# A change to a kernel

A Trainium2 kernel in Tile. Each change is traced through the code before it is run; then its result is given, and at the end why.

## The inputs

From the reference program:

~~~python
D_MODEL = 1024
BATCH = 1
SEQ = 1024
DEPTH = 2
CTX_LEN = 256
GRID_W = 64
NA_HEADS = 4
NA_HEAD_DIM = 64
NA_WIN_ROWS = 8
NA_WIN_COLS = 16
NA_QBLOCK_COLS = 16
NA_KBLOCK_COLS = 32
MLA_HEADS = 4
MLA_NOPE_DIM = 64
MLA_ROPE_DIM = 32
MLA_V_DIM = 64
MLA_Q_RANK = 256
MLA_KV_RANK = 128
MLA_QBLOCK = 128
CM_GROUPS = 4
CM_GROUP_DIM = 64
CM_CHUNK = 128
SC_WIDTH = 256
SC_TAPS = 3
NA_WIDTH = NA_HEADS * NA_HEAD_DIM
MLA_WIDTH = MLA_HEADS * MLA_V_DIM
CM_WIDTH = CM_GROUPS * CM_GROUP_DIM
D_MIX = NA_WIDTH + MLA_WIDTH + CM_WIDTH + SC_WIDTH
IN_SIZES = (NA_WIDTH, NA_WIDTH, NA_WIDTH, NA_WIDTH,
            MLA_Q_RANK, MLA_KV_RANK, MLA_ROPE_DIM, MLA_WIDTH,
            CM_WIDTH, CM_WIDTH, CM_WIDTH,
            SC_WIDTH, SC_WIDTH, SC_WIDTH, SC_WIDTH)
D_IN = sum(IN_SIZES)
IN_SPLIT_POINTS = tuple(int(s) for s in np.cumsum(IN_SIZES)[:-1])
ROPE_BASE = 10000.0
NORM_EPS = 1e-6
NEG_INF = -1e9
kernel_name = "hybrid_headgroup_diffusion_block"
def setup_inputs(seed: int = 0) -> dict:
    key = jax.random.key(seed)
    ks = jax.random.split(key, 24)
    f32 = jnp.float32
    def nrm(k, shape, scale):
        return jax.random.normal(k, shape, f32) * scale
    return {
        "x": nrm(ks[0], (BATCH, SEQ, D_MODEL), 1.0),
        "c": nrm(ks[1], (BATCH, D_MODEL), 1.0),
        "ctx": nrm(ks[2], (BATCH, CTX_LEN, D_MODEL), 1.0),
        "c_ctx": nrm(ks[3], (D_MODEL,), 1.0),
        "norm_g": 1.0 + nrm(ks[4], (DEPTH, D_MODEL), 0.02),
        "w_mod": nrm(ks[5], (DEPTH, D_MODEL, 3 * D_MODEL), 0.5 * D_MODEL ** -0.5),
        "b_mod": nrm(ks[6], (DEPTH, 3 * D_MODEL), 0.01),
        "w_in": nrm(ks[7], (DEPTH, D_MODEL, D_IN), D_MODEL ** -0.5),
        "na_rpb": nrm(ks[8], (DEPTH, NA_HEADS, 2 * NA_WIN_ROWS - 1, 2 * NA_WIN_COLS - 1), 0.1),
        "mla_qn_g": 1.0 + nrm(ks[9], (DEPTH, MLA_Q_RANK), 0.02),
        "mla_w_uq": nrm(ks[10], (DEPTH, MLA_Q_RANK, MLA_HEADS * (MLA_NOPE_DIM + MLA_ROPE_DIM)), MLA_Q_RANK ** -0.5),
        "mla_kvn_g": 1.0 + nrm(ks[11], (DEPTH, MLA_KV_RANK), 0.02),
        "mla_w_ukv": nrm(ks[12], (DEPTH, MLA_KV_RANK, MLA_HEADS * (MLA_NOPE_DIM + MLA_V_DIM)), MLA_KV_RANK ** -0.5),
        "cm_ln_g": 1.0 + nrm(ks[13], (DEPTH, CM_WIDTH), 0.02),
        "cm_w_s": nrm(ks[14], (DEPTH, CM_GROUPS, CM_CHUNK, CM_CHUNK), CM_CHUNK ** -0.5),
        "cm_b_s": 1.0 + nrm(ks[15], (DEPTH, CM_GROUPS, CM_CHUNK), 0.02),
        "sc_w": nrm(ks[16], (DEPTH, SC_TAPS, SC_WIDTH), SC_TAPS ** -0.5),
        "w_out": nrm(ks[17], (DEPTH, D_MIX, D_MODEL), D_MIX ** -0.5),
        "final_g": 1.0 + nrm(ks[18], (D_MODEL,), 0.02),
    }
def setup_inputs(seed=0):
    import zlib
    import numpy as np
    out = dict(_drawn_inputs(seed))
    spreads = {}
    factors = {'ctx': 4.721,
     'norm_g': 6.786,
     'b_mod': 5.656,
     'na_rpb': 64.0,
     'mla_qn_g': 45.49,
     'mla_w_uq': 4.696,
     'mla_kvn_g': 49.529,
     'cm_ln_g': 64.0,
     'cm_b_s': 64.0,
     'final_g': 8.28}
    for name, (base, spread) in spreads.items():
        noise = np.random.default_rng([zlib.crc32(name.encode()), seed]).standard_normal(out[name].shape)
        drawn = base * np.exp(spread * noise) if base else spread * noise
        out[name] = jnp.asarray(drawn.astype(out[name].dtype))
    for name, factor in factors.items():
        out[name] = (out[name] * factor).astype(out[name].dtype)
    return out
~~~

## The kernel

This version passes the check below. Parts that the changes do not touch are left out, as marked.

~~~python
from contextlib import ExitStack
import numpy as np
import concourse.bass as bass
import concourse.tile as tile
from concourse import mybir
from concourse.masks import make_identity
from concourse._compat import with_exitstack
F32 = mybir.dt.float32
F32R = mybir.dt.float32r
AF = mybir.ActivationFunctionType
ALU = mybir.AluOpType
AX = mybir.AxisListType
PSUM = bass.MemoryType.PSUM
DRAM = bass.MemoryType.DRAM
D = 1024
SEQ = 1024
CTX = 256
TOK = SEQ + CTX
DEPTH = 2
# ... lines 20 to 27 left out
KC = D // 128
CHUNKS = ((0, 512), (512, 512), (1024, 256))
# ... lines 30 to 36 left out
BLOCKS = ("cu0", "cu1", "cg0", "cg1", "dc0", "dh0", "db0", "dg0", "dc1", "dh1", "db1", "dg1",
          "ckv0", "cq0", "cq1", "ak0", "ak1", "aq0", "aq1", "bg0", "bg1", "ag0", "ag1")
KCS = (0, 8, 24, 32)
CLS = (0, 1, 1, 2)
V_NG, V_BM, V_QN, V_KV, V_LN, V_SC, V_FG = 0, 8, 32, 34, 35, 37, 43
NV = 51
def _rope_tables():
    nf = 8
    t = np.arange(SEQ)
# ... lines 46 to 51 left out
    c = np.stack([cos, cos], axis=2).reshape(SEQ, 32)
    s = np.stack([-sin, sin], axis=2).reshape(SEQ, 32)
# ... lines 54 to 56 left out
def _bias_index():
    out = np.empty((2, 3, 128, 384), np.int64)
    for half in range(2):
        for cls, cb in enumerate((0, 1, 3)):
            q = np.arange(128)
            r = 8 * half + q // 16
            qc = cb * 16 + q % 16
            i = np.arange(384) // 32
            j = np.arange(384) % 32
            kr = 4 * half + i
            kc = KCS[cb] + j
            rs = np.clip(r - 4, 0, 8)
            cs = np.clip(qc - 8, 0, 48)
            ok = ((kr[None] >= rs[:, None]) & (kr[None] < rs[:, None] + 8)
                  & (kc[None] >= cs[:, None]) & (kc[None] < cs[:, None] + 16))
            ri = kr[None] - r[:, None] + 7
            ci = np.clip(kc[None] - qc[:, None], -15, 15) + 15
            out[half, cls] = np.where(ok, ri * 31 + ci, 15 * 31)
    return out
@with_exitstack
def backbone(ctx: ExitStack, tc: tile.TileContext, a, yT, dbg=None):
    nc = tc.nc
    act, dve, pool, sp = nc.scalar, nc.vector, nc.gpsimd, nc.sync
    dbg = dbg or {}
    const = ctx.enter_context(tc.tile_pool(name="const", bufs=1))
    sb = ctx.enter_context(tc.tile_pool(name="sb", bufs=1))
# ... lines 83 to 96 stand in the diff
        elif len(shape) == 3:
            v = v.rearrange("p (a b c) -> p a b c", a=shape[0], b=shape[1])
        return v
    def PS(tag, shape):
        uid[0] += 1
        n = int(np.prod(shape))
        t = ps.tile([128, 512], F32, tag=tag, name=f"ps{tag}{uid[0]}", bufs={"b": 5, "t": 2, "v": 1}[tag])
        v = t[:, :n]
        if len(shape) == 2:
            v = v.rearrange("p (a b) -> p a b", a=shape[0])
        elif len(shape) == 3:
            v = v.rearrange("p (a b c) -> p a b c", a=shape[0], b=shape[1])
        return v
    def C(name, shape, dt=F32, bufs=1):
        uid[0] += 1
        return const.tile([128] + list(shape), dt, tag=name, name=f"{name}_{uid[0]}", bufs=bufs)
    def after(inst, prev):
        if prev is not None:
# ... lines 115 to 118 left out
    class Pe:
        chained, last = False, None
        def _next(self, m):
            if self.chained:
                after(m, self.last)
                self.last = m
            return m
        def matmul(self, *p, **k):
            return self._next(nc.tensor.matmul(*p, **k))
        def transpose(self, *p, **k):
            return self._next(nc.tensor.transpose(*p, **k))
        def chain(self, on):
            self.chained, self.last = on, None
    pe = Pe()
    def f(ap):
        return ap.bitcast(F32)
    def mm3(out, ops, prev=None):
        n = 3 * len(ops)
        i = 0
        last = None
        for lh, ll, rh, rl in ops:
            for l_, r_ in ((lh, rh), (lh, rl), (ll, rh)):
                m = pe.matmul(out, l_, r_, start=(i == 0), stop=(i == n - 1))
                if i == 0:
                    after(m, prev)
                last = m
                i += 1
        return last
    ident = C("ident", [128])
# ... lines 148 to 187 left out
    def sumsq_add(acc, kc, xa, tag="tmp"):
# ... lines 189 to 191 left out
        else:
            sq = T(tag, [512])
            act.activation(sq[:, :n], xa, AF.Square)
            dve.tensor_tensor(acc[:, :n], acc[:, :n], sq[:, :n], ALU.add)
    def stats_finish(acc, n, more=None):
        nt = n // 128
# ... lines 198 to 226 left out
    def mod_group(l, gi):
# ... lines 228 to 235 left out
        pc = PS("t", [2, 2])
# ... lines 237 to 246 left out
    def mod_group_dve(l, gi):
# ... lines 248 to 256 left out
        pc = T("s", [2, 2, 1])
        dve.tensor_tensor(pc[:, :, :nc_], part[:, :, :nc_, 0:1], part[:, :, :nc_, 1:2], ALU.add)
        mod_store(l, gi, pc[:, :, :, 0], nc_)
    def mod_store(l, gi, pc, nc_=2):
# ... lines 261 to 269 left out
    def split(hi, lo, raw, hi_eng="act", lo_eng="pool"):
        if hi_eng == "act":
            act.copy(hi, raw)
        elif hi_eng == "pool":
            pool.tensor_scalar(hi, raw, 1.0, None, ALU.mult)
        else:
            dve.tensor_copy(hi, raw)
        (pool if lo_eng == "pool" else dve).tensor_tensor(lo, raw, f(hi), ALU.subtract)
    def w_load(src):
        raw = T("wr", [1024])
        sp.dma_start(raw, src)
        return raw
    def w_block(src, scale=None, raw=None, **k):
        if raw is None:
            raw = w_load(src)
        hi, lo = T("wh", [1024], F32R), T("wl", [1024], F32R)
        if scale is None:
            split(hi, lo, raw, **k)
        else:
            act.activation(hi, raw, AF.Copy, scale=scale)
            dve.scalar_tensor_tensor(lo, raw, scale, f(hi), ALU.mult, ALU.subtract)
        return hi.rearrange("p (k n) -> p k n", k=8), lo.rearrange("p (k n) -> p k n", k=8)
    def w_tok(src, ncol, tags=("wh", "wl")):
        out = []
        for hf in range(2):
            th, tl = tags if hf else ("st", "st")
            hi, lo = T(th, [4, ncol], F32R), T(tl, [4, ncol], F32R)
            for q in range(2):
                raw = T("wr", [2, ncol])
                sp.dma_start(raw, src[hf][:, q * 2 * ncol:(q + 1) * 2 * ncol].rearrange("p (k n) -> p k n", k=2))
                split(hi[:, 2 * q:2 * q + 2, :], lo[:, 2 * q:2 * q + 2, :], raw)
            out.append((hi, lo))
        return lambda kc, hl: out[kc // 4][hl][:, kc % 4, :]
# ... lines 303 to 306 left out
        for kc in range(KC):
            h_one(m, c, kc, cond, n, bc, H)
    def h_one(m, c, kc, cond, n, bc, H):
        if c < 2:
            H[c, kc] = T("g", [2, 512], F32R)
            hi, lo = H[c, kc][:, 0, :], H[c, kc][:, 1, :]
        else:
# ... lines 314 to 316 left out
            hi, lo = t[:, kc % 2, 0, :], t[:, kc % 2, 1, :]
        xa = xap(kc, c)
        tmp = T("tmp", [512])[:, :n]
        dve.scalar_tensor_tensor(tmp, xa, m["A"][:, kc, cond:cond + 1], bc, ALU.mult, ALU.mult)
        act.activation(hi, tmp, AF.Identity, bias=m["B"][:, kc, cond:cond + 1])
# ... lines 322 to 324 left out
    def layer(l, H):
        last = l == DEPTH - 1
        v = vecs[l]
        def hap(c, kc, hl):
            if c < 2:
                return H[c, kc][:, hl, :]
            return H[c, kc - kc % 2][:, kc % 2, hl, :]
# ... lines 332 to 338 left out
        scr = {k: dr.tile(s, F32, name=f"scr_{k}{l}", tag=f"scr_{k}{l}") for k, s in
# ... lines 340 to 342 left out
        def map_(fc, c):
            if c < 2:
                if (fc, c) not in M:
                    M[fc, c] = T("x", [512])
                return M[fc, c]
            if (fc // 2, 2) not in M:
                M[fc // 2, 2] = T("x", [2, 256])
            return M[fc // 2, 2][:, fc % 2, :]
        all_chunks = (0, 1, 2) if not last else (0, 1)
        def proj(name, chunks, evac, scale=None):
            b_ = BLOCKS.index(name)
            hi, lo = w_block(a["wtb"][l, b_], scale, first_raw.get((l, b_)))
            for c in chunks:
                p = PS("b", [CHUNKS[c][1]])
                mm3(p, [(hi[:, kc, :], lo[:, kc, :], hap(c, kc, 0), hap(c, kc, 1)) for kc in range(KC)])
                evac(c, p)
            if fillers:
                fillers.pop(0)()
        def gate(c, p, fc):
            n = CHUNKS[c][1]
            sg = T("tmp", [512])[:, :n]
            act.activation(sg, p, AF.Silu)
            m = map_(fc, c)
            pool.tensor_tensor(m, m, sg, ALU.mult)
# ... lines 367 to 370 left out
        def cu(c):
            for j, (hi, lo) in enumerate(cuw):
                p = PS("b", [CHUNKS[c][1]])
                mm3(p, [(hi[:, kc, :], lo[:, kc, :], hap(c, kc, 0), hap(c, kc, 1)) for kc in range(KC)])
                act.activation(map_(4 + j, c), p, AF.Gelu)
        vns = {}
        def cv_tokens(c):
            nt = CHUNKS[c][1] // 128
            vns[c] = T("g", [nt, 4, 64])
            for i in range(nt):
                t = c * 4 + i
                p = PS("b", [256])
                mm3(p, [(htok(t, kc, 0), htok(t, kc, 1), wcv(kc, 0), wcv(kc, 1)) for kc in range(KC)])
                gv = T("v1", [4, 64])
# ... lines 385 to 392 left out
                dve.tensor_scalar(ve, mv[:, :, 1], EPS, None, ALU.add)
                r = rstd_of(ve, 4)
                for g in range(4):
                    dve.tensor_scalar(vns[c][:, i, g, :], gv[:, g, :], mv[:, g, 0:1], r[:, g:g + 1],
                                      ALU.subtract, ALU.mult)
        def cv_gate(c):
            nt = CHUNKS[c][1] // 128
            for j in range(2):
                sgp = PS("b", [nt, 128])
                for i in range(nt):
                    for g in (2 * j, 2 * j + 1):
                        pe.matmul(sgp[(g % 2) * 64:(g % 2) * 64 + 64, i, :], vns[c][:, i, g, :], wsT[:, g, :],
                                  start=True, stop=True)
                t2 = T("tmp", [nt, 128])
                dve.scalar_tensor_tensor(t2, sgp, v[:, V_LN + j:V_LN + j + 1],
                                         bs[:, j, :].unsqueeze(1).to_broadcast([128, nt, 128]), ALU.mult, ALU.add)
                m = map_(4 + j, c).rearrange("p (t n) -> p t n", n=128)
                pool.tensor_tensor(m, m, t2, ALU.mult)
        if l == 0:
            for c in all_chunks:
                cu(c)
            for _ in range(2):
                fillers.pop(0)()
        wcv = early.get(l) or w_tok(a["wcv"][l], 256)
        for c in all_chunks:
            if l > 0:
                cu(c)
# ... lines 420 to 470 stand in the diff
            sq = T("tmp", [512])[:, :n]
            act.activation(sq, p, AF.Square)
            raw = T("tmp", [512])[:, :n]
            act.activation(raw, p, AF.Copy, scale=v[:, V_KV:V_KV + 1])
            pss = PS("t", [nt, 2])
            for i in range(nt):
                pe.matmul(pss[:, i, :], sq[:, i * 128:(i + 1) * 128], ones, start=True, stop=True)
            ve = T("s", [nt])
            dve.tensor_scalar(ve, pss[:, :, 0], 1.0 / 128, EPS, ALU.mult, ALU.add)
            pb = bcast_rows(rstd_of(ve, nt), nt)
            dve.tensor_tensor(raw, raw, pb, ALU.mult)
            st = T("st", [2, 512], F32R)[:, :, :n]
# ... lines 483 to 505 stand in the diff
            for c in all_chunks:
                nt = CHUNKS[c][1] // 128
                pss = PS("t", [nt, 2])
                for i in range(nt):
                    pe.matmul(pss[:, i, :], cqsq[c][:, i * 128:(i + 1) * 128], ones, start=True, stop=True)
                dve.tensor_scalar(ve[:, c * 4:c * 4 + nt], pss[:, :, 0], 1.0 / 256, EPS, ALU.mult, ALU.add)
            r = rstd_of(ve, nq)
            sm = float(np.float32(96) ** np.float32(-0.5))
            dve.tensor_scalar(rq[:, 0, :nq], r, sm, None, ALU.mult)
            dve.tensor_scalar(rq[:, 1, :nq], r, -sm, None, ALU.mult)
        def k_evac(c, p, j):
            o, n = CHUNKS[c]
            st = T("st", [2, 512], F32R)[:, :, :n]
# ... lines 519 to 526 stand in the diff
                s0 = st[:, 0, :].rearrange("p (b r n) -> p b r n", b=4, r=8)
                s1 = st[:, 1, :].rearrange("p (b r n) -> p b r n", b=4, r=8)
            else:
                pv_, s0, s1 = p, st[:, 0, :], st[:, 1, :]
# ... lines 531 to 572 stand in the diff
            sp.dma_start(raw, a["wuq"][l])
            hi, lo = T("wr", [2, 512], F32R), T("wr", [2, 512], F32R)
            for k in range(2):
                s_ = v[:, V_QN + k:V_QN + k + 1]
                act.activation(hi[:, k, :], raw[:, k * 512:(k + 1) * 512], AF.Copy, scale=s_)
                dve.scalar_tensor_tensor(lo[:, k, :], raw[:, k * 512:(k + 1) * 512], s_, f(hi[:, k, :]),
                                         ALU.mult, ALU.subtract)
            up["q"] = hi, lo
            raw = T("st", [512])
            sp.dma_start(raw, a["wukv"][l])
            t = T("g", [2, 512], F32R)
            split(t[:, 0, :], t[:, 1, :], raw)
            up["k"] = t[:, 0, :], t[:, 1, :]
            for c in (2, 0, 1):
                o, n = CHUNKS[c]
                ck[c] = T("g", [2, n], F32R)
                pool.dma_start(ck[c], scr["ck"][:, :, o:o + n].rearrange("h p n -> p h n"))
            for c in (0, 1) if last else (2, 0, 1):
                o, n = CHUNKS[c]
                if c == 2:
                    t = T("g", [2, 2, n], F32R)
                for j in range(2):
                    cq[c, j] = t[:, j] if c == 2 else T("g", [2, n], F32R)
                    pool.dma_start(cq[c, j], scr["cq"][:, j * 128:(j + 1) * 128, o:o + n].rearrange("h p n -> p h n"))
        ev = [0]
        def evac(dst, src):
            ev[0] += 1
            if ev[0] % 2 == 0:
                dve.tensor_copy(dst, src)
            else:
                act.copy(dst, src)
        def row_sums(rs, nq_):
            ssum = T("s", [nq_, 2, 1])
            dve.tensor_reduce(ssum, rs, AX.X, ALU.add)
            rc = T("s", [nq_, 2, 1])
            dve.reciprocal(rc, ssum)
            rb = T("tmp", [nq_, 2, 64])
            dve.tensor_copy(rb, rc.to_broadcast([128, nq_, 2, 64]))
            return rb
        def normalise(rb, nq_, m_view, pv, shape3=None):
            pb = PS("t", [nq_ * 128])
            for q in range(nq_):
                pe.transpose(pb[:, q * 128:(q + 1) * 128], rb[:, q].rearrange("p h n -> p (h n)"), ident)
            g = T("tmp", [nq_ * 128])
            gv = g if shape3 is None else g.rearrange(shape3[0], **shape3[1])
            pbv = pb if shape3 is None else pb.rearrange(shape3[0], **shape3[1])
# ... lines 619 to 622 left out
        def mla_keys(pair):
# ... lines 624 to 626 left out
            for c in (2, 0, 1):
                o, n = CHUNKS[c]
                p = PS("b", [n])
                s_ = slice(pair * 128, pair * 128 + 128)
# ... lines 631 to 639 left out
        def mla_values():
            ukh, ukl = up["k"]
            for c in range(3):
                nt = CHUNKS[c][1] // 128
                vt = T("g", [nt, 256])
                for i in range(0, nt, 2):
                    p = PS("b", [2, 256])
                    prev = None
                    for k in range(2):
                        s_ = slice((i + k) * 128, (i + k + 1) * 128)
# ... lines 650 to 652 left out
        class Mla:
            def __init__(self, pair, q0, cidx, keys):
                self.pair, self.q0, self.cidx, self.keys = pair, q0, cidx, keys
                self.o = q0 - CHUNKS[cidx][0]
                self.ks = [8, 9] + (list(range(8)) if len(keys) > 1 else [])
                self.P, self.pts = {}, {}
            def prep(self):
# ... lines 660 to 665 left out
                for h in range(2):
                    s_ = slice((2 * pair + h) * 128, (2 * pair + h + 1) * 128)
# ... lines 668 to 678 left out
            def scores(self, h, t):
# ... lines 680 to 682 left out
                st = {}
                def product(i):
                    c = keys[i]
                    K, Q = Ks[self.pair], self.Q
                    if i == 0:
                        st["mx"], st["sps"] = T("s", [len(keys)]), []
                    s_ = PS("b", [CHUNKS[c][1]])
                    mm3(s_, [(Q[:, 0, h, qs], Q[:, 1, h, qs], K[h, c][:, 0, :], K[h, c][:, 1, :])])
                    dve.reduce_max(st["mx"][:, i:i + 1], s_, AX.X)
                    st["sps"].append(s_)
                    if i + 1 == len(keys):
                        softmax()
                def softmax():
# ... lines 696 to 703 left out
                    pc = T("pc", [256])
# ... lines 705 to 712 left out
            def transpose(self, n):
                kk = self.ks[n]
                pt_ = PS("t", [2, 256])
                for h in range(2):
                    for t in range(2):
                        pe.transpose(pt_[:, h, t * 128:(t + 1) * 128], self.P[h, t, kk], ident)
                self.pts[n] = T("pt", [2, 256])
                evac(self.pts[n], pt_)
            def values(self, n):
# ... lines 722 to 724 left out
                for h in range(2):
                    hh = 2 * self.pair + h
# ... lines 727 to 756 left out
        class Na:
            groups = {}
            def __init__(self, half, pair, cb):
                self.half, self.pair, self.cb = half, pair, cb
                self.PT = {}
            def group(self):
                k = (self.half, self.pair)
                if k not in self.groups:
                    qd = []
                    for h in range(2):
                        hh = 2 * self.pair + h
# ... lines 768 to 775 left out
            def prep(self):
                if self.cb == 2:
                    self.bt = na_units[na_units.index(self) - 1].bt
                    return
                self.bt = T("st", [2, 384])
                sp.dma_start(self.bt, a["nab"][l, 2 * self.pair:2 * self.pair + 2, self.half, CLS[self.cb]]
                             .rearrange("h p n -> p h n"))
            def scores(self):
                half, pair, cb = self.half, self.pair, self.cb
                qs = slice(cb * 128, cb * 128 + 128)
                st = {}
# ... lines 787 to 800 left out
                def context():
                    g = self.group()
                    qd, rs, mx, pl, pc = g["qd"], g["rs"], st["mx"], self.pl, self.pc
                    s_ = PS("b", [2, 256])
# ... lines 805 to 820 left out
            def transpose(self, n):
                js = self.jobs[n]
                pt_ = PS("t", [len(js), 128])
                for k, (i, h) in enumerate(js):
                    src = (self.pl[:, h, i * 128:i * 128 + 128] if i < 3
                           else self.pc[h][:, (i - 3) * 128:(i - 2) * 128])
                    pe.transpose(pt_[:, k, :], src, ident)
                self.PT[n] = T("pt", [len(js), 128])
                evac(self.PT[n], pt_)
            def values(self, n):
# ... lines 831 to 834 left out
                for k, (i, h) in enumerate(self.jobs[n]):
                    hh = 2 * self.pair + h
# ... lines 837 to 860 left out
        class Both:
            def __init__(self, small, large):
                self.small, self.large = small, large
            def prep(self):
                self.small.prep()
                self.large.prep()
# ... lines 867 to 877 left out
        class NaCtx:
            def __init__(self, pair):
                self.pair = pair
                self.P = {}
            def prep(self):
                self.qd = T("st", [2, 2, 256], F32R)
                for hl in range(2):
                    for dup in range(2):
                        pool.dma_start(self.qd[dup * 64:dup * 64 + 64, hl],
                                       scr["q"][hl, self.pair * 128:self.pair * 128 + 128, 1024:1280]
                                       .rearrange("(h p) n -> p h n", p=64))
                self.rs = T("s", [2, 2, 1])
            def scores(self, t):
                s_ = PS("b", [2, 256])
# ... lines 892 to 901 left out
                pc = [T("pc", [256]) for _ in range(2)]
# ... lines 903 to 908 left out
            def steps(self):
                pts = {}
                def transpose(kk):
                    pt_ = PS("t", [2, 256])
                    for h in range(2):
                        for t in range(2):
                            pe.transpose(pt_[:, h, t * 128:(t + 1) * 128], self.P[t][h][:, kk * 128:(kk + 1) * 128],
                                         ident)
                    pts[kk] = T("pt", [2, 256])
                    evac(pts[kk], pt_)
                def first():
                    transpose(0)
                    transpose(1)
                def second():
                    pv = PS("v", [256])
                    for kk in range(2):
                        for h in range(2):
                            hh = 2 * self.pair + h
# ... lines 927 to 948 left out
        def out_block(fb, chunks, w=None, **k):
            hi, lo = w or w_block(a["wout"][l, fb], **k)
            rows = slice(fb * 128, fb * 128 + 128)
            for key in chunks:
# ... lines 953 to 971 left out
                if not last and c < 2:
                    sp.dma_start(x1[rows, o:o + n], xa)
                if key == (1, 256, 256) and fb == 7:
                    more[key] = T("tmp", [512])
# ... lines 976 to 978 left out
                if last:
                    act.activation(xa, xa, AF.Copy, scale=v[:, V_FG + fb:V_FG + fb + 1])
        def finish(key):
            c, s0, n = key
            bc = stats_finish(accs[key], n, more.get(key))
            if not last:
                make_h(l + 1, c, bc, Hn)
                return
            o = CHUNKS[c][0] + s0
            if n == 256:
                for i in range(4):
                    xa = xs[i, key]
                    (pool if i == 0 else dve).tensor_tensor(xa, xa, bc.unsqueeze(1).to_broadcast([128, 2, n]), ALU.mult)
                    (sp, act)[i % 2].dma_start(yT[i * 256:i * 256 + 256, o:o + n].rearrange("(k p) n -> p k n", p=128), xa)
                return
            for fb in range(8):
                xa = x[fb, c]
                (pool if fb % 3 == 2 else dve).tensor_tensor(xa, xa, bc, ALU.mult)
                sp.dma_start(yT[fb * 128:fb * 128 + 128, o:o + n], xa)
        na_units = [Na(half, pair, cb) for half in range(2) for pair in range(2) for cb in range(4)]
        units = []
        for pair in range(2):
            for qb in range(4):
                un = Mla(pair, qb * 256, qb // 2, (0, 1, 2))
                units.append(Both(Mla(pair, 1024, 2, (2,)), un) if qb == 0 and not last else un)
        n0 = len(units)
        units += na_units if last else [Both(NaCtx(i), un) if i < 2 else un for i, un in enumerate(na_units)]
        k0 = (0, 0, 512)
        fetch = {"kc": na_ctx_keys, "vc": na_ctx_values}
        for i in range(4):
            fetch[f"k{i}"] = lambda i=i: na_keys(i)
            fetch[f"v{i}"] = lambda i=i: na_values(i)
            fetch[f"q{i}"] = na_units[4 * i].group
        before = {}
        for at, names in LOADS:
            before.setdefault(n0 + at, []).extend(fetch[n] for n in names.split())
        behind = {na_units[5]: [lambda: merged(0, FCS[:4])], na_units[6]: [lambda: merged(0, FCS[4:6])],
                  na_units[7]: [lambda: merged(0, FCS[6:7])], na_units[8]: [lambda: merged(0, FCS[7:])]}
        for fb in range(8):
            behind.setdefault(na_units[8 + fb], []).append(lambda fb=fb: out_block(fb, [k0], hi_eng="pool"))
# ... lines 1019 to 1030 stand in the diff
            if u + 1 < len(units):
                ps_.insert(len(ps_) // 2 if u + 1 < n0 else 0, units[u + 1].prep)
            queue += ps_
            ends.append(len(queue))
        ahead = [min(e + LEAD + 1, ends[-1]) if u + 1 < n0 else ends[min(u + 1, len(units) - 1)]
                 for u, e in enumerate(ends)] + [ends[-1]]
        at = 0
        def scores_to(n):
            nonlocal at
            while at < n:
# ... lines 1041 to 1043 left out
        mla_values()
        mla_keys(1)
        pe.chain(True)
        for u, un in enumerate(units):
            for fn in before.get(u, []):
                fn()
            scores_to(ahead[u])
            steps = un.steps()
            for k, step in enumerate(steps):
# ... lines 1053 to 1058 stand in the diff
            ks2 = [(1, 0, 512), (2, 0, 256)]
            for fb in range(8):
                out_block(fb, ks2, lo_eng="dve")
                if fb == 0:
                    finish(k0)
                if fb == EARLY:
                    early[l + 1] = w_tok(a["wcv"][l + 1], 256, ("g", "g"))
            for k in ks2:
                finish(k)
        else:
            ws = {fb: (T("g", [1024], F32R), T("g", [1024], F32R)) for fb in range(8)}
            raws = [T(("wr", "wh", "wl")[fb % 3], [1024]) for fb in range(8)]
            for fb in range(8):
                sp.dma_start(raws[fb], a["wout"][l, fb])
            for i in range(2):
                k = (1, 256 * i, 256)
                for fb in range(8):
                    if i == 0:
                        split(*ws[fb], raws[fb], lo_eng="dve" if fb % 2 == 0 else "pool")
                    out_block(fb, [k], [t.rearrange("p (k n) -> p k n", k=8) for t in ws[fb]])
                    if fb == 0:
                        finish(k0 if i == 0 else (1, 0, 256))
            finish((1, 256, 256))
        return Hn
    layer_vecs(0)
    bcs = []
    def x_stats(c):
        n = CHUNKS[c][1]
        acc = T("pt", [512])
        for kc in range(KC):
            sumsq_add(acc, kc, xap(kc, c), "pt")
# ... lines 1090 to 1095 stand in the diff
            load_x(i)
        elif kind == "m":
            mod_load(0, i)
        elif kind == "w":
            raws[0, i] = w_load(a["wtb"][0, i])
        elif kind == "s":
            x_stats(i)
        elif kind == "g":
            mod_group(0, i)
# ... lines 1105 to 1110 stand in the diff
    tabc = C("tabc", [1])
    sp.dma_start(tabc, a["tabc"])
    cond_rows()
    x1 = dr.tile([D, SEQ], F32, name="x1", tag="x1")
    layer_vecs(1)
    todo_mod = [(0, gi) for gi in range(8, 12)] + [(1, gi) for gi in range(12)]
    def mod_filler(i):
        if i > 0:
            mod_group_dve(*todo_mod[i - 1])
# ... lines 1120 to 1122 left out
    for l in range(DEPTH):
        H = layer(l, H)
def _layout(i):
# ... lines 1126 to 1133 left out
    for l in range(DEPTH):
# ... lines 1135 to 1139 left out
        for j in range(2):
            vec[l, :, V_SC + 3 * j:V_SC + 3 * j + 3] = i["sc_w"][l][:, j * 128:(j + 1) * 128].T
# ... lines 1142 to 1198 left out
~~~

## The check

Each version is built for the chip and then run in the instruction-level simulator with its race detector on. The run must end, and the outputs must be finite and agree with the reference within bounds. A version can fail by a data race, a semaphore race, a deadlock, NaN or inf, wrong values, a read of memory that it has not written, or a refusal by the build. The simulator fills memory that was never written with NaN and refuses most reads of bytes that still belong to an earlier tile. Tile gives a tile its slot at its first write; tiles of one tag take their slots in the order in which the code first writes them, while other ready work may be reordered; a deadlock over slots is found when the kernel is built. The race detector takes semaphore waits and drains, with what follows from them, as order. Queue order serves between TensorE's matmuls and transposes, except in the row-tile case below; on another engine it does not order a compute instruction's write after an earlier compute instruction's read, whatever the distance. It also counts as data races, when nothing orders them, two engines on one PSUM bank and 32-partition quadrant, reads included; two matmuls from different row tiles of one tiling mode into one bank and quadrant; and two Pool instructions in which different Q7 cores both read or both write the same 16 partitions, the cores being counted from each operand's start partition. A wait on an engine's compute instruction covers its earlier compute instructions. Most reads of SBUF or PSUM bytes last written under another tensor's name are refused, padding included.

## Change 1, to the kernel above

~~~diff
--- before.py
+++ after.py
@@ -83,14 +83,24 @@
     ps = ctx.enter_context(tc.tile_pool(name="ps", bufs=1, space=PSUM))
     dr = ctx.enter_context(tc.tile_pool(name="dr", bufs=1, space=DRAM))
     uid = [0]
-    BUFS = {"x": 20, "g": 24, "wr": 2, "wh": 2, "wl": 2, "st": 2, "tmp": 6, "pt": 6, "v1": 3, "pc": 8, "s": 12}
+    home = {}
+    class Phase:
+        def __init__(self, name, tags):
+            self.cm, self.tags = tc.tile_pool(name=name, bufs=1, reuse_waits="tile"), tags
+            p = self.cm.__enter__()
+            home.update({t: p for t in tags})
+        def close(self):
+            for t in self.tags:
+                del home[t]
+            self.cm.__exit__(None, None, None)
+    BUFS = {"x": 20, "g": 24, "wr": 2, "wh": 2, "wl": 2, "st": 2, "tmp": 6, "pt": 6, "v1": 3, "pc": 8, "s": 12, "o": 4}
     SIZE = {"x": 512, "g": 1024, "wr": 1024, "wh": 1152, "wl": 1152, "st": 1152, "tmp": 512, "pt": 512,
-            "v1": 256, "pc": 256, "s": 40}
+            "v1": 256, "pc": 256, "s": 40, "o": 1024}
     def T(tag, shape, dt=F32):
         uid[0] += 1
         n = int(np.prod(shape))
         assert n <= SIZE[tag], (tag, shape)
-        t = sb.tile([128, SIZE[tag]], dt, tag=tag, name=f"{tag}{uid[0]}", bufs=BUFS[tag])
+        t = home.get(tag, sb).tile([128, SIZE[tag]], dt, tag=tag, name=f"{tag}{uid[0]}", bufs=BUFS[tag])
         v = t[:, :n]
         if len(shape) == 2:
             v = v.rearrange("p (a b) -> p a b", a=shape[0])
@@ -420,51 +430,22 @@
             cv_tokens(c)
             if c > 0:
                 cv_gate(c - 1)
-        cv_tail = [lambda: cv_gate(all_chunks[-1])]
-        for j in range(2):
-            proj(f"cg{j}", all_chunks, lambda c, p: gate(c, p, 4 + j))
-            while cv_tail:
-                cv_tail.pop()()
-        for j in range(2):
-            fc = 6 + j
-            w = [v[:, V_SC + 3 * j + i:V_SC + 3 * j + i + 1] for i in range(3)]
-            proj(f"dc{j}", all_chunks, lambda c, p: act.copy(map_(fc, c), p))
-            zl = T("g", [1024])
-            zc = None if last else T("tmp", [256])
-            def conv_in(c, p):
-                z = zl[:, c * 512:(c + 1) * 512] if c < 2 else zc
-                dve.tensor_tensor(z, p, map_(fc, c), ALU.mult)
-            proj(f"dh{j}", all_chunks, conv_in)
-            for c in all_chunks:
-                n = CHUNKS[c][1]
-                o, z, zn = (c * 512, zl, 1024) if c < 2 else (0, zc, 256)
-                m = map_(fc, c)
-                pool.tensor_scalar(m, z[:, o:o + n], w[1], None, ALU.mult)
-                s = 1 if o == 0 else 0
-                dve.scalar_tensor_tensor(m[:, s:], z[:, o + s - 1:o + n - 1], w[0], m[:, s:], ALU.mult, ALU.add)
-                e = n - 1 if o + n == zn else n
-                dve.scalar_tensor_tensor(m[:, :e], z[:, o + 1:o + 1 + e], w[2], m[:, :e], ALU.mult, ALU.add)
-            def mulb(c, p):
-                m = map_(fc, c)
-                dve.tensor_tensor(m, p, m, ALU.mult)
-            proj(f"db{j}", all_chunks, mulb)
-            proj(f"dg{j}", all_chunks, lambda c, p: gate(c, p, fc))
         def spill(dst, src):
             sp.dma_start(dst, src)
-        wav = w_tok(a["wav"][l], 288)
         KR = T("tmp", [10, 32])
         tabt = T("tmp", [2, 8, 32])
         sp.dma_start(tabt, a["tabt"])
-        for t in range(10):
+        def av_tile(t, wav):
             p = PS("b", [288])
             mm3(p, [(htok(t, kc, 0), htok(t, kc, 1), wav(kc, 0), wav(kc, 1)) for kc in range(KC)])
             sv = T("v1", [256])
             act.copy(sv, p[:, :256])
             spill(scr["v"][t * 128:(t + 1) * 128, :], sv)
             dve.tensor_copy(KR[:, t, :], p[:, 256:288])
-        for cb in range(4):
-            spill(scr["vw"][cb].rearrange("(r c) n -> r c n", c=32),
-                  scr["v"][:SEQ, :].rearrange("(r c) n -> r c n", c=64)[:, KCS[cb]:KCS[cb] + 32, :])
+        def av_windows():
+            for cb in range(4):
+                spill(scr["vw"][cb].rearrange("(r c) n -> r c n", c=32),
+                      scr["v"][:SEQ, :].rearrange("(r c) n -> r c n", c=64)[:, KCS[cb]:KCS[cb] + 32, :])
         def ckv_evac(c, p):
             o, n = CHUNKS[c]
             nt = n // 128
@@ -483,23 +464,20 @@
             act.copy(st[:, 0, :], raw)
             dve.tensor_tensor(st[:, 1, :], raw, f(st[:, 0, :]), ALU.subtract)
             spill(scr["ck"][:, :, o:o + n].rearrange("h p n -> p h n"), f(st))
-        proj("ckv0", (0, 1, 2), ckv_evac)
         rq = C("rq", [2, 10], bufs=2)
         def cq_evac(c, p, j):
             o, n = CHUNKS[c]
-            sq = T("tmp" if j else "x", [512])[:, :n]
-            if j == 0:
-                cqsq[c] = sq
+            second = c in cqsq
+            sq = T("tmp" if second else "x", [512])[:, :n]
+            cqsq.setdefault(c, sq)
             act.activation(sq, p, AF.Square)
             st = T("st", [2, 512], F32R)[:, :, :n]
             act.copy(st[:, 0, :], p)
             dve.tensor_tensor(st[:, 1, :], p, f(st[:, 0, :]), ALU.subtract)
             spill(scr["cq"][:, j * 128:(j + 1) * 128, o:o + n].rearrange("h p n -> p h n"), f(st))
-            if j:
+            if second:
                 pool.tensor_tensor(cqsq[c], cqsq[c], sq, ALU.add)
         cqsq = {}
-        for j in range(2):
-            proj(f"cq{j}", all_chunks, lambda c, p: cq_evac(c, p, j))
         def cq_stats():
             nq = 8 if last else 10
             ve = T("s", [10])[:, :nq]
@@ -519,8 +497,11 @@
             act.copy(st[:, 0, :], p)
             dve.tensor_tensor(st[:, 1, :], p, f(st[:, 0, :]), ALU.subtract)
             spill(scr["k"][:, j * 128:(j + 1) * 128, o:o + n].rearrange("h p n -> p h n"), f(st))
-        def q_evac(c, p, j):
+        def q_evac(c, p, j, scale=1.0):
             o, n = CHUNKS[c]
+            if scale != 1.0:
+                p, raw = T("tmp", [512]), p
+                act.activation(p, raw, AF.Copy, scale=scale)
             st = T("st", [2, 512], F32R)[:, :, :n]
             if c < 2:
                 pv_ = p.rearrange("p (r b n) -> p b r n", r=8, b=4)
@@ -531,42 +512,204 @@
             act.copy(s0, pv_)
             dve.tensor_tensor(s1, pv_, f(s0), ALU.subtract)
             spill(scr["q"][:, j * 128:(j + 1) * 128, o:o + n].rearrange("h p n -> p h n"), f(st))
-        KRd = T("g", [8, 128])
-        KRc = T("tmp", [2, 128])
-        krt = T("tmp", [2, 8, 32])
-        k5 = KR[:, 0:8, :].rearrange("p t (a h n) -> p (t a) h n", a=2, h=2)
-        s5 = tabt[:, 1, :, :].rearrange("p t (a h n) -> p (t a) h n", a=2, h=2)
-        d5 = krt[:, 1, :, :].rearrange("p t (a h n) -> p (t a) h n", a=2, h=2)
-        pool.tensor_tensor(krt[:, 0, :, :], KR[:, 0:8, :], tabt[:, 0, :, :], ALU.mult)
-        for hh in range(2):
-            pool.tensor_tensor(d5[:, :, hh, :], k5[:, :, 1 - hh, :], s5[:, :, hh, :], ALU.mult)
-        for i in range(4):
-            pool.tensor_tensor(KRd[:, :, i * 32:(i + 1) * 32], krt[:, 0, :, :], krt[:, 1, :, :], ALU.add)
-            pool.tensor_copy(KRc[:, :, i * 32:(i + 1) * 32], KR[:, 8:10, :])
-        for j in range(2):
-            proj(f"ak{j}", (0, 1, 2), lambda c, p: k_evac(c, p, j))
-            if j == 0:
-                cq_stats()
-        for c in range(3):
-            o, n = CHUNKS[c]
-            nt = n // 128
-            pk = PS("t", [nt, 128])
-            for i in range(nt):
-                pe.transpose(pk[:, i, :], KRd[:, c * 4 + i, :] if c < 2 else KRc[:, i, :], ident)
-            st = T("st", [2, 512], F32R)[:, :, :n]
-            act.copy(st[64:128, 0, :], pk[64:128])
-            dve.tensor_tensor(st[64:128, 1, :], pk[64:128], f(st[64:128, 0, :]), ALU.subtract)
-            spill(scr["kr"][:, :, o:o + n].rearrange("h p n -> p h n"), f(st[64:128]))
-        for j in range(2):
-            proj(f"aq{j}", all_chunks, lambda c, p: q_evac(c, p, j), scale=0.125)
-        for j in range(2):
-            proj(f"bg{j}", all_chunks, lambda c, p: act.activation(map_(2 + j, c), p, AF.Silu))
-        agw = [w_block(a["wtb"][l, BLOCKS.index(f"ag{j}")]) for j in range(2)]
+        def kr_rotate():
+            KRd = T("g", [8, 128])
+            KRc = T("tmp", [2, 128])
+            krt = T("tmp", [2, 8, 32])
+            k5 = KR[:, 0:8, :].rearrange("p t (a h n) -> p (t a) h n", a=2, h=2)
+            s5 = tabt[:, 1, :, :].rearrange("p t (a h n) -> p (t a) h n", a=2, h=2)
+            d5 = krt[:, 1, :, :].rearrange("p t (a h n) -> p (t a) h n", a=2, h=2)
+            pool.tensor_tensor(krt[:, 0, :, :], KR[:, 0:8, :], tabt[:, 0, :, :], ALU.mult)
+            for hh in range(2):
+                pool.tensor_tensor(d5[:, :, hh, :], k5[:, :, 1 - hh, :], s5[:, :, hh, :], ALU.mult)
+            for i in range(4):
+                pool.tensor_tensor(KRd[:, :, i * 32:(i + 1) * 32], krt[:, 0, :, :], krt[:, 1, :, :], ALU.add)
+                pool.tensor_copy(KRc[:, :, i * 32:(i + 1) * 32], KR[:, 8:10, :])
+            return KRd, KRc
+        def kr_transpose(KRd, KRc):
+            for c in range(3):
+                o, n = CHUNKS[c]
+                nt = n // 128
+                pk = PS("t", [nt, 128])
+                for i in range(nt):
+                    pe.transpose(pk[:, i, :], KRd[:, c * 4 + i, :] if c < 2 else KRc[:, i, :], ident)
+                st = T("st", [2, 512], F32R)[:, :, :n]
+                act.copy(st[64:128, 0, :], pk[64:128])
+                dve.tensor_tensor(st[64:128, 1, :], pk[64:128], f(st[64:128, 0, :]), ALU.subtract)
+                spill(scr["kr"][:, :, o:o + n].rearrange("h p n -> p h n"), f(st[64:128]))
+        nop = [0]
+        def w_op(raw):
+            t = T(("wh", "wl")[nop[0] % 2], [2, 512], F32R)
+            nop[0] += 1
+            split(t[:, 0, :], t[:, 1, :], raw)
+            return t.rearrange("p h (k n) -> p h k n", k=4)
+        R = {}
+        def right_sums(i):
+            t = {}
+            for k, (c, kc) in enumerate(((0, i), (1, i), (1, i + 4), (0, i + 4))):
+                t[k] = T("x", [512])
+                (pool if k == 3 else dve).tensor_tensor(t[k], f(H[c, kc][:, 0, :]), f(H[c, kc][:, 1, :]), ALU.add)
+            R["11", i], R["21", i], R["22", i] = H[0, i], H[0, i + 4], H[1, i + 4]
+            for name, o, p_, q_ in (("1", 0, 1, 0), ("3", 1, 2, 1), ("2", 2, 2, 0), ("4", 3, 3, 2)):
+                dve.tensor_tensor(t[o], t[p_], t[q_], ALU.subtract)
+                r = R[name, i] = T("o" if i < 2 and name in "23" else "g", [2, 512], F32R)
+                split(r[:, 0, :], r[:, 1, :], t[o], lo_eng="dve" if name in "12" else "pool")
+        def product(p, w, name, first=True):
+            n = 0
+            for i in range(4):
+                r = R[name, i]
+                for wl_, rl_ in ((0, 0), (0, 1), (1, 0)):
+                    pe.matmul(p, w[:, wl_, i, :], r[:, rl_, :], start=first and n == 0, stop=n == 11,
+                              skip_group_check=True)
+                    n += 1
+        def proj2(base, evac, mid=None):
+            r = {}
+            for j in range(2):
+                for k in range(2):
+                    r[j, k] = T("x", [512])
+                    sp.dma_start(r[j, k], a["wtb"][l, BLOCKS.index(f"{base}{j}")][:, k * 512:(k + 1) * 512])
+            q = T("wr", [2, 512])
+            a11, a12 = w_op(r[0, 0]), w_op(r[0, 1])
+            dve.tensor_tensor(q[:, 1, :], r[0, 0], r[1, 0], ALU.subtract)
+            dve.tensor_tensor(r[1, 0], r[1, 0], r[1, 1], ALU.add)
+            dve.tensor_tensor(q[:, 0, :], r[1, 0], r[0, 0], ALU.subtract)
+            dve.tensor_tensor(r[0, 1], r[0, 1], q[:, 0, :], ALU.subtract)
+            s2, s1 = w_op(q[:, 0, :]), w_op(r[1, 0])
+            x_, y_ = PS("b", [512]), PS("b", [512])
+            product(x_, a11, "11")
+            m1 = T("tmp", [512])
+            act.copy(m1, x_)
+            product(y_, a12, "21")
+            dve.tensor_tensor(m1, y_, m1, ALU.add)
+            evac(0, m1, 0)
+            s3 = w_op(q[:, 1, :])
+            product(x_, s2, "2", False)
+            u2 = T("tmp", [512])
+            act.copy(u2, x_)
+            s4 = w_op(r[0, 1])
+            z_ = PS("b", [512])
+            product(z_, s1, "1")
+            z5 = T("tmp", [512])
+            dve.tensor_copy(z5, z_)
+            if mid is not None:
+                mid()
+            a22 = w_op(r[1, 1])
+            product(x_, s3, "3", False)
+            dve.tensor_tensor(z5, x_, z5, ALU.add)
+            evac(1, z5, 1)
+            product(z_, s4, "22", False)
+            dve.tensor_tensor(u2, z_, u2, ALU.add)
+            evac(1, u2, 0)
+            product(x_, a22, "4", False)
+            evac(0, x_, 1)
+        def block_c(name, c, evac):
+            hi, lo = w_block(a["wtb"][l, BLOCKS.index(name)])
+            p = PS("b", [CHUNKS[c][1]])
+            mm3(p, [(hi[:, kc, :], lo[:, kc, :], hap(c, kc, 0), hap(c, kc, 1)) for kc in range(KC)])
+            evac(c, p)
+        def standard():
+            cv_tail = [lambda: cv_gate(all_chunks[-1])]
+            for j in range(2):
+                proj(f"cg{j}", all_chunks, lambda c, p: gate(c, p, 4 + j))
+                while cv_tail:
+                    cv_tail.pop()()
+            for j in range(2):
+                fc = 6 + j
+                w = [v[:, V_SC + 3 * j + i:V_SC + 3 * j + i + 1] for i in range(3)]
+                proj(f"dc{j}", all_chunks, lambda c, p: act.copy(map_(fc, c), p))
+                zl = T("g", [1024])
+                zc = None if last else T("tmp", [256])
+                def conv_in(c, p):
+                    z = zl[:, c * 512:(c + 1) * 512] if c < 2 else zc
+                    dve.tensor_tensor(z, p, map_(fc, c), ALU.mult)
+                proj(f"dh{j}", all_chunks, conv_in)
+                for c in all_chunks:
+                    n = CHUNKS[c][1]
+                    o, z, zn = (c * 512, zl, 1024) if c < 2 else (0, zc, 256)
+                    m = map_(fc, c)
+                    pool.tensor_scalar(m, z[:, o:o + n], w[1], None, ALU.mult)
+                    s = 1 if o == 0 else 0
+                    dve.scalar_tensor_tensor(m[:, s:], z[:, o + s - 1:o + n - 1], w[0], m[:, s:], ALU.mult, ALU.add)
+                    e = n - 1 if o + n == zn else n
+                    dve.scalar_tensor_tensor(m[:, :e], z[:, o + 1:o + 1 + e], w[2], m[:, :e], ALU.mult, ALU.add)
+                def mulb(c, p):
+                    m = map_(fc, c)
+                    dve.tensor_tensor(m, p, m, ALU.mult)
+                proj(f"db{j}", all_chunks, mulb)
+                proj(f"dg{j}", all_chunks, lambda c, p: gate(c, p, fc))
+            wav = w_tok(a["wav"][l], 288)
+            for t in range(10):
+                av_tile(t, wav)
+            av_windows()
+            proj("ckv0", (0, 1, 2), ckv_evac)
+            for j in range(2):
+                proj(f"cq{j}", all_chunks, lambda c, p: cq_evac(c, p, j))
+            kr = kr_rotate()
+            for j in range(2):
+                proj(f"ak{j}", (0, 1, 2), lambda c, p: k_evac(c, p, j))
+                if j == 0:
+                    cq_stats()
+            kr_transpose(*kr)
+            for j in range(2):
+                proj(f"aq{j}", all_chunks, lambda c, p: q_evac(c, p, j), scale=0.125)
+            for j in range(2):
+                proj(f"bg{j}", all_chunks, lambda c, p: act.activation(map_(2 + j, c), p, AF.Silu))
+        def paired():
+            right_sums(0)
+            right_sums(1)
+            cv_gate(1)
+            proj("ckv0", (2, 1, 0), ckv_evac)
+            for j in range(2):
+                block_c(f"ak{j}", 2, lambda c, p: k_evac(c, p, j))
+            wav = w_tok(a["wav"][l], 288)
+            for t in (8, 9, 4, 5, 6, 7):
+                av_tile(t, wav)
+            right_sums(2)
+            right_sums(3)
+            for t in range(4):
+                av_tile(t, wav)
+            av_windows()
+            kr = kr_rotate()
+            proj2("cg", lambda c, p, j: gate(c, p, 4 + j))
+            kr_transpose(*kr)
+            proj2("dc", lambda c, p, j: act.copy(map_(6 + j, c), p))
+            z = {}
+            def conv_in(c, p, j):
+                z[j, c] = T("x", [512])
+                dve.tensor_tensor(z[j, c], p, map_(6 + j, c), ALU.mult)
+            proj2("dh", conv_in)
+            for j in range(2):
+                w = [v[:, V_SC + 3 * j + i:V_SC + 3 * j + i + 1] for i in range(3)]
+                for c in range(2):
+                    m = map_(6 + j, c)
+                    pool.tensor_scalar(m, z[j, c], w[1], None, ALU.mult)
+                    for d, s_, k in ((m[:, 1:], z[j, c][:, :511], 0), (m[:, :511], z[j, c][:, 1:], 2),
+                                     (m[:, 0:1], z[j, 0][:, 511:], 0) if c else (m[:, 511:], z[j, 1][:, 0:1], 2)):
+                        dve.scalar_tensor_tensor(d, s_, w[k], d, ALU.mult, ALU.add)
+            def mulb(c, p, j):
+                m = map_(6 + j, c)
+                dve.tensor_tensor(m, p, m, ALU.mult)
+            proj2("db", mulb)
+            proj2("dg", lambda c, p, j: gate(c, p, 6 + j))
+            proj2("cq", cq_evac)
+            proj2("ak", k_evac)
+            cq_stats()
+            proj2("aq", lambda c, p, j: q_evac(c, p, j, 0.125))
+            proj2("bg", lambda c, p, j: act.activation(map_(2 + j, c), p, AF.Silu))
+        agw = []
+        def ag_weights():
+            agw.extend(w_block(a["wtb"][l, BLOCKS.index(f"ag{j}")]) for j in range(2))
         def ag(c):
             for j, (hi, lo) in enumerate(agw):
                 p = PS("b", [CHUNKS[c][1]])
                 mm3(p, [(hi[:, kc, :], lo[:, kc, :], hap(c, kc, 0), hap(c, kc, 1)) for kc in range(KC)])
                 act.activation(map_(j, c), p, AF.Silu)
+        if last:
+            ph = Phase("prj", ("o",))
+            paired()
+        else:
+            standard()
+            ag_weights()
         ck, cq, up = {}, {}, {}
         def mla_load():
             raw = T("st", [1024])
@@ -1019,12 +1162,16 @@
         order = (0, 1) if last else (2, 0, 1)
         if last:
             mla_load()
-        for c in order[:-1]:
-            ag(c)
-            if c == 2:
-                mla_load()
-        units[0].prep()
-        ag(order[-1])
+            proj2("ag", lambda c, p, j: act.activation(map_(j, c), p, AF.Silu), units[0].prep)
+            ph.close()
+        else:
+            for c in order[:-1]:
+                ag(c)
+                if c == 2:
+                    mla_load()
+            units[0].prep()
+            ag(order[-1])
+        ph = Phase("att", ("pt", "pc"))
         queue, ends = [], []
         for u, un in enumerate(units):
             ps_ = un.pieces()
@@ -1053,6 +1200,7 @@
                 step()
                 scores_to(ahead[u] + (ahead[u + 1] - ahead[u]) * (k + 1) // len(steps))
         pe.chain(False)
+        ph.close()
         merged(1)
         if not last:
             merged(2, range(8))
@@ -1090,6 +1238,7 @@
         bcs.append(stats_finish(acc, n))
     H = {}
     raws = {}
+    ph = Phase("begin", ("pt",))
     for op in STARTUP:
         kind, i = op[0], int(op[1])
         if kind == "x":
@@ -1105,6 +1254,7 @@
         else:
             for c in map(int, op[2:]):
                 h_one(mod[0], c, i, 0 if c < 2 else 1, CHUNKS[c][1], bcs[c], H)
+    ph.close()
     first_raw = raws
     tab = C("tab", [1024])
     sp.dma_start(tab, a["tab"])
~~~

### Trace

1. The hunks, in order.
   - Pools: `Phase` opens a pool and routes tags through `home`. New tag `o` has 4 bufs of 1024 words. `T` picks its pool by tag.
   - The cg, dc, dh, db and dg loop is moved. `av_tile` and `av_windows` become functions.
   - `cq_evac` decides by `second = c in cqsq`. `q_evac` gains `scale` through a `tmp` tile.
   - `kr_rotate` (tag `g`, two `tmp`) and `kr_transpose` (PSUM `t`, tag `st`) become functions.
   - New: `w_op` (wh/wl), `right_sums` (x, g, o), `product` (PSUM b), `proj2` (x, wr, tmp, three b banks), `block_c`.
   - `standard()` serves layer 0 and `paired()` serves layer 1. `ag_weights` is split off.
   - The last layer's ag goes through `proj2` with `units[0].prep` as `mid`. The `att` phase holds pt/pc, and the `begin` phase holds pt.

2. Space. The `o` tiles take 4 × 4096 = 16384 bytes. The tags pt (12288) and pc (8192) no longer occupy `sb` by their own pool while `prj` is open, 20480 bytes in all. The `prj` peak is 4096 bytes below the former peak, and `att` equals the former one. Whether a left-out line uses pt or pc outside a phase is not visible. Nothing printed grows.

3. Is the seven-product algebra right? With A[j,k] the weights and B[k,c] the activations, `q[:, 1]` = A11−A21, `r[1,0]` = A21+A22, `q[:, 0]` = that sum −A11, and `r[0,1]` = A12−`q[:, 0]`. In `right_sums`, t0 = B11, t1 = B12, t2 = B22, t3 = B21. "1" = B12−B11, "3" = B22−B12, "2" = B22−"1", and "4" = B21−"2". The last carries the opposite sign to Winograd's T4, so the accumulating `product(x_, a22, "4", False)` adds where the textbook form subtracts. C11 = P1+P2 goes to (c0, j0), and U3+P5 to (c1, j1). U2+P5+S4·B22 goes to (c1, j0), and U3+A22·"4" to (c0, j1). The values agree.

4. PSUM continuation. `product(x_, a11, "11")` starts with start=True and sets the written bits of all 512 columns. Later calls use `first=False`. The Trainium skill's PSUM page says a matmul without `first_mm` adds where the bit is set, and allows a synchronised read in mid-group. `x_` and `z_` each own a bank, so no other group clears them. ScalarE and VectorE reads between products are ordered by tile dependencies. This is sound.

5. `cq_evac` order in `proj2`: (0, j0), (1, j1), (1, j0), (0, j1). The first call per c stores `sq` in x and the second adds. With one call per j for each c, the sum of squares is complete before `cq_stats`. Rows use j itself, so the spill goes to the right half.

6. The convolution across chunks. For c = 0, `m[:, 511:]` adds z[j,1][0]·w2, and for c = 1, `m[:, 0:1]` adds z[j,0][511]·w0. Interior slices have 511 elements on both sides. Correct.

7. Slots of tag `g` in layer 1, 24 in all. `h_one` puts `H[c, kc]` for c < 2 in `g`: 16 tiles. Chunk 2's tile tag stands in left-out lines, but its readers (ckv0, `block_c`, tiles 8 and 9) end before the point of interest, so it cannot lower the count.
   - `right_sums(0)` and `(1)`: "1" and "4" go to `g`, "3" and "2" to `o`. That is 4 in `g` and 4 in `o`, which fills `o` exactly.
   - `right_sums(2)` and `(3)`: `i < 2` is false, so all four names go to `g`: 8 more.
   - R therefore holds 12 tiles of `g`.

8. Which H tiles stay live? `R["11", i], R["21", i], R["22", i] = H[0, i], H[0, i + 4], H[1, i + 4]` keeps 4 + 4 + 4 = 12. H[1, 0..3] die after ckv0, tiles 4 to 7 and their own `right_sums` reads. Their four slots serve `right_sums(3)`, which reads H[1, 3] into an x tile before it writes R. Live after `right_sums(3)`: 12 + 12 = 24, every slot.

9. Early trips: does `right_sums(1)` stall on `vns[1]`, whose reader `cv_gate(1)` comes later? `cv_gate(1)` needs only b, `tmp` and existing x tiles, none queued behind the stalled `g` tile, so it can be scheduled ahead. That one drains.

10. Next comes `kr = kr_rotate()`, with `KRd = T("g", [8, 128])`. It is first written by `pool.tensor_tensor(KRd[...])`, and it is the 25th tile. Can any of the 24 be released first? Every `proj2` call reads names 11, 21, 2, 1, 3, 22 and 4 for all i. The final reader is `proj2("ag", ...)`. So KRd's slot comes only after ag has begun its products.

11. Does ag need anything behind KRd? `kr_transpose` stands after `proj2("cg")`; `pe.transpose(pk[:, i, :], KRd[...])` feeds `act.copy(st[64:128, 0, :], pk[64:128])`, the first write of an `st` tile. Tiles of one tag are first written in code order, so `st` of `cq_evac`, `k_evac` and `q_evac` come behind it. In `proj2("cq")`, `act.copy(st[:, 0, :], p)` cannot issue for m1, so that tmp tile stays live. u2, z5 and `x_` of cq then stay live too.

12. Counting `tmp` (6): krt waits for KRd's adds and KRc waits for the transposes, 2 held. KR and tabt can go, since their readers do not need KRd. cg, dc, dh, db and dg need at most m1/u2/z5 and one gate tile at once, and they pass. At cq, m1, u2 and z5 wait for `st`, making 5, and the second-call `sq` makes 6. ak's m1 finds no slot. The tmp tiles of aq and ag queue behind it by tag order, so ag cannot evacuate m1 in order and its later products stay behind.

13. Can ag's first products run anyway, to free H[0, 0..3]? Its wh/wl tiles follow those of cq, ak and aq, and its b banks follow theirs. cq's `x_` is held by its last evacuation. ak's `x_` needs `act.copy(m1, x_)`, which has no tmp slot, so ak's `product(x_, s2, "2", False)` must not overwrite before that read. It holds wh/wl tiles, and ag's w_op tiles come behind them. The cycle is closed: KRd → R and H tiles → ag → ak/cq evacuation → `st` of `kr_transpose` → KRd.

14. `mla_load` before ag also asks for 8 `g` tiles, but those would be met by the 14 that the first four products release before `mid`. It adds nothing to the cycle.

15. Weighing: algebra, PSUM accumulation and convolution edges hold. The slot count 12 + 12 + 1 against 24 does not depend on a schedule, and it meets the build's slot allocation before any run. The expected result is a deadlock over slots in layer 1, found when the kernel is built.

Verdict before the run: it deadlocks (chance of passing: 6 in 100).

### Result

The version deadlocked.

~~~text
DeadlockException: Deadlock detected!
Tile g2011_9567 (needed by I-9573, InstTensorTensor from kernel.py::526) is waiting for a slot of tag 'g' of pool 'sb' (bufs=24); all of that tag's slots are held by g1690_7685, g1692_7690, g1694_7695, g1696_7700, g1698_7705, g1700_7710, g1702_7715, g1704_7720, g1788_8265, g1790_8270, g1792_8275, g1794_8280, g1908_8911, g1911_8923, g1916_8935, g1919_8947, g1991_9408, g1992_9412, g1993_9416, g1994_9420, g1999_9432, g2000_9436, g2001_9440, g2002_9444.
Tile tmp2166_10545 (needed by I-10546, InstTensorCopy from kernel.py::588) is waiting for a slot of tag 'tmp' of pool 'sb' (bufs=6); all of that tag's slots are held by tmp2012_9568, tmp2013_9569, tmp2137_10355, tmp2141_10391, tmp2144_10409, tmp2163_10511.
Tile wh2186_10652 (needed by I-10653, InstTensorCopy from kernel.py::282) is waiting for a slot of tag 'wh' of pool 'sb' (bufs=2); all of that tag's slots are held by wh2165_10530, wh2170_10565.
Tile wl2194_10700 (needed by I-10701, InstTensorCopy from kernel.py::282) is waiting for a slot of tag 'wl' of pool 'sb' (bufs=2); all of that tag's slots are held by wl2167_10547, wl2187_10659.
If the tiles on a line above must be live at the same time, raise bufs= for their tag or give some of them another tag.
  line 1346, in kernel: build(nc, arrays)
  line 1339, in build: with tile.TileContext(nc, schedule_with_timeline_sim=True) as tc:
~~~

## Trying a fix

Steps 7 to 14 found it: `g2011` is `KRd`, the 25th tile of a 24-slot tag, and the `tmp`, `wh` and `wl` lines are its followers. The repair moves `KRd` to a fifth `o` slot. The same slip follows in `wr`: `mla_load` keeps `up["q"]` there while ag's `q` asks for a slot.

~~~diff
--- before.py
+++ after.py
@@ -94,5 +94,5 @@
                 del home[t]
             self.cm.__exit__(None, None, None)
-    BUFS = {"x": 20, "g": 24, "wr": 2, "wh": 2, "wl": 2, "st": 2, "tmp": 6, "pt": 6, "v1": 3, "pc": 8, "s": 12, "o": 4}
+    BUFS = {"x": 20, "g": 24, "wr": 2, "wh": 2, "wl": 2, "st": 2, "tmp": 6, "pt": 6, "v1": 3, "pc": 8, "s": 12, "o": 5}
     SIZE = {"x": 512, "g": 1024, "wr": 1024, "wh": 1152, "wl": 1152, "st": 1152, "tmp": 512, "pt": 512,
             "v1": 256, "pc": 256, "s": 40, "o": 1024}
@@ -514,5 +514,5 @@
             spill(scr["q"][:, j * 128:(j + 1) * 128, o:o + n].rearrange("h p n -> p h n"), f(st))
         def kr_rotate():
-            KRd = T("g", [8, 128])
+            KRd = T("o" if last else "g", [8, 128])
             KRc = T("tmp", [2, 128])
             krt = T("tmp", [2, 8, 32])
@@ -569,5 +569,5 @@
                     r[j, k] = T("x", [512])
                     sp.dma_start(r[j, k], a["wtb"][l, BLOCKS.index(f"{base}{j}")][:, k * 512:(k + 1) * 512])
-            q = T("wr", [2, 512])
+            q = T("wr" if mid is None else "o", [2, 512])
             a11, a12 = w_op(r[0, 0]), w_op(r[0, 1])
             dve.tensor_tensor(q[:, 1, :], r[0, 0], r[1, 0], ALU.subtract)
~~~

Layer 1 keeps 24 `g` tiles and five `o` tiles: four R tiles and `KRd`. The transposes free `KRd`, and ag's `q` takes that slot, so the two `wr` tiles of `up["q"]` may live on. Five `o` tiles take 20480 bytes, exactly what pt and pc took. At ag, `x` reaches at most 20 of 20. The left-out preparation and any pt or pc tile outside a phase remain the main risks. Chance of passing: 77 in 100.

The patched version passed the check.

The pass confirms that a fifth `o` slot for `KRd` breaks the cycle; the patched version was not run on a chip. It cures the fault and keeps the change, giving up the 4096 bytes that `prj` had spared. The cited "Steps 7 to 14" err inside: `tmp2166`, the tile that waits, is the `u2` of `ak`, not its `m1`. No run tested the `wr` hunk alone, and its need rests on a guess at left-out lines of `prep`.

## Why change 1 failed

The rule that decides: tiles of one tag are first written in code order, as the check says, and a slot comes back only after its tile's last access. Before the change no R tile stood in `g`, so `KRd` found a slot among the dead tiles. In `wr`, the weights of `ag` were loaded before `mla_load()`; a tile written after that call likely waits for the preps.

On a chip. The build stops while the instructions are being ordered, so no program exists and nothing reaches a chip.

The trace in hindsight. Steps 7, 8 and 10 decided it, and the message confirmed their count. Step 12 is false in "the second-call `sq` makes 6. ak's m1 finds no slot": both second-call squares are absent from the holders, and the sixth, tmp2163, is ak's m1. Step 13 repeats it in "`act.copy(m1, x_)`, which has no tmp slot". The cycle itself stands. Step 14 counted only `g` tiles for `mla_load` and missed both `wr` slots, a likely second deadlock that the patched version avoids by giving the `q` of `ag` an `o` slot. That second deadlock was never seen in a run and rests on left-out lines of `prep`, which are taken to read `hi, lo`. The deadlock does not test the algebra and PSUM findings of steps 3 and 4, but the patched version keeps those lines and bears them out.

To carry over. When a change keeps tiles of one tag live up to a later call, count them against `bufs` at each new tile of that tag in between, and follow what queues behind that tile in its consumers' tags; repeat the count for every tag a moved load takes.
